# A change to a kernel

A Trainium2 kernel in Tile for eight cores. Each change is traced through the code before it is run; then its result is given, and at the end why.

## The inputs

From the reference program:

~~~python
D_MODEL = 1024
BATCH = 1
SEQ = 2048
DEPTH = 1
CHUNK = 64
N_META = 16
HEAD_DIM = 64
A_HEADS = 8
A_KV_HEADS = 2
A_WINDOW = 128
A_WINDOW_CHUNKS = A_WINDOW // CHUNK
B_HEADS = 8
B_KV_RANK = 128
IDX_HEADS = 8
IDX_DIM = 64
TOPK_MAX = 256
B_Q_BLOCK = 64
D_FF = -(-8 * D_MODEL // (3 * 256)) * 256
DEEPNORM_ALPHA = (2 * DEPTH) ** 0.25
DEEPNORM_BETA = (8 * DEPTH) ** -0.25
A_Q = A_HEADS * HEAD_DIM
A_KV = A_KV_HEADS * HEAD_DIM
B_Q = B_HEADS * HEAD_DIM
IN_COLS = (A_Q, A_KV, A_KV, B_Q, B_KV_RANK, IDX_HEADS * IDX_DIM, IDX_DIM, IDX_HEADS, 2 * D_MODEL)
IN_WIDTH = sum(IN_COLS)
kernel_name = "hybrid_swa_sink_dsa_gated_deepnorm"
_drawn_inputs = setup_float32
def setup_float32(seed: int = 0) -> dict:
    key = jax.random.key(0)
    ks = jax.random.split(key, 24)
    def nrm(k, shape, scale):
        return jax.random.normal(k, shape, jnp.float32) * scale
    beta = DEEPNORM_BETA
    return {
        "x": nrm(ks[0], (BATCH, SEQ, D_MODEL), 1.0),
        "meta_tokens": nrm(ks[1], (N_META, D_MODEL), 1.0),
        "ln0_g": 1.0 + nrm(ks[2], (D_MODEL,), 0.02),
        "ln0_b": nrm(ks[3], (D_MODEL,), 0.02),
        "w_in": nrm(ks[4], (DEPTH, D_MODEL, IN_WIDTH), D_MODEL ** -0.5),
        "b_gate": nrm(ks[5], (DEPTH, 2 * D_MODEL), 0.02),
        "kv_norm_g": 1.0 + nrm(ks[6], (DEPTH, B_KV_RANK), 0.02),
        "w_uk": nrm(ks[7], (DEPTH, B_HEADS, B_KV_RANK, HEAD_DIM), B_KV_RANK ** -0.5),
        "w_uv": nrm(ks[8], (DEPTH, B_HEADS, B_KV_RANK, HEAD_DIM), B_KV_RANK ** -0.5),
        "k_idx_g": 1.0 + nrm(ks[9], (DEPTH, IDX_DIM), 0.02),
        "k_idx_b": nrm(ks[10], (DEPTH, IDX_DIM), 0.02),
        "sinks": nrm(ks[11], (DEPTH, A_HEADS), 0.5),
        "w_o_a": nrm(ks[12], (DEPTH, A_Q, D_MODEL), A_Q ** -0.5 * beta),
        "w_o_b": nrm(ks[13], (DEPTH, B_Q, D_MODEL), B_Q ** -0.5 * beta),
        "w_out": nrm(ks[14], (DEPTH, D_MODEL, D_MODEL), D_MODEL ** -0.5 * beta),
        "ln1_g": 1.0 + nrm(ks[15], (DEPTH, D_MODEL), 0.02),
        "ln1_b": nrm(ks[16], (DEPTH, D_MODEL), 0.02),
        "w_ff_gate": nrm(ks[17], (DEPTH, D_MODEL, D_FF), D_MODEL ** -0.5),
        "w_ff_up": nrm(ks[18], (DEPTH, D_MODEL, D_FF), D_MODEL ** -0.5),
        "w_ff_down": nrm(ks[19], (DEPTH, D_FF, D_MODEL), D_FF ** -0.5 * beta),
        "ln2_g": 1.0 + nrm(ks[20], (DEPTH, D_MODEL), 0.02),
        "ln2_b": nrm(ks[21], (DEPTH, D_MODEL), 0.02),
    }
def setup_float32(seed=0):
    import zlib
    import numpy as np
    out = dict(_drawn_inputs(seed))
    spreads = {}
    factors = {'meta_tokens': 8.0,
     'b_gate': 8.0,
     'kv_norm_g': 8.0,
     'k_idx_g': 5.134,
     'k_idx_b': 6.364,
     'sinks': 8.0,
     'ln1_g': 2.748,
     'ln1_b': 2.729,
     'ln2_g': 2.953,
     'ln2_b': 2.749}
    for name, (base, spread) in spreads.items():
        noise = np.random.default_rng([zlib.crc32(name.encode()), seed]).standard_normal(out[name].shape)
        drawn = base * np.exp(spread * noise) if base else spread * noise
        out[name] = __import__('jax').numpy.asarray(drawn.astype(out[name].dtype))
    for name, factor in factors.items():
        out[name] = (out[name] * factor).astype(out[name].dtype)
    return out
def setup_inputs():
    return {k: jnp.asarray(v).astype(jnp.bfloat16) for k, v in setup_float32(0).items()}
~~~

## The kernel

This version passes the check below. Parts that the changes do not touch are left out, as marked.

~~~python
from contextlib import ExitStack
import numpy as np
import concourse.bass as bass
import concourse.tile as tile
from concourse import mybir
# ... lines 6 to 12 stand in the diff
GROUPS = [list(range(8))]
NIT = 10
TOPK = 256
NEG = -1.0e30
ALPHA = 2.0 ** 0.25
DFF = 2816
SLOPE = [2.0 ** -(h + 1) for h in range(8)]
def input_shard_spec():
    return {}
UNIT = 2.0 ** -100
C_ROW, C_KOWN, C_MASK, C_SWA, C_QSC, C_PW, C_I8, C_END = 0, 8, 264, 520, 936, 940, 956, 972
def _ncols(r, t):
    return (r if t == 0 else 15 - r) * 128 + 144
def _tables():
    tb = np.zeros((8, 128, C_END), np.float32)
    p = np.arange(128)
    for c in range(8):
        for t in range(2):
# ... lines 31 to 47 left out
            for half in range(2):
                n = n_all - (64 if half == 0 else 0)
                chi = np.sqrt(max(n_all / TOPK - 1.0, 0.0))
                clo = np.sqrt(max(n_all / max(n - TOPK + 1, 1) - 1.0, 0.0))
                r = slice(64 * half, 64 * half + 64)
                tb[c, r, C_ROW + t] = 0.5 * (chi + clo) * 1.01
                tb[c, r, C_ROW + 2 + t] = 0.5 * (chi - clo)
                tb[c, r, C_ROW + 4 + t] = NEG * 0.1 if n <= TOPK else -NEG
        for j in range(4):
            tb[c, :64, C_QSC + j] = 0.125 / SLOPE[2 * j]
            tb[c, 64:, C_QSC + j] = 0.125 / SLOPE[2 * j + 1]
# ... lines 59 to 65 stand in the diff
        live.sort(key=lambda e: e[2] / e[1])
        e = live[0]
        try:
            next(e[0])
            e[2] += 1
        except StopIteration:
            live.remove(e)
def _chain(*gens):
    for g in gens:
        yield from g
def kernel(tc: tile.TileContext, ins: dict, outs: list) -> None:
    nc = tc.nc
    V, S, G, PE, Y = nc.vector, nc.scalar, nc.gpsimd, nc.tensor, nc.sync
# ... lines 79 to 85 stand in the diff
    pids = {e: h.partition_id() for e, h in ((E.PE, PE), (E.DVE, V), (E.Activation, S), (E.Pool, G))}
    pids[E.SP] = pid
    x = ins["x"][0, :, :]
    w_in = ins["w_in"][0, :, :].rearrange("(kb p) c -> p kb c", p=128)
    es = ExitStack()
    with es:
        cp = es.enter_context(tc.tile_pool(name="const", bufs=1))
        wp = es.enter_context(tc.tile_pool(name="w8k", bufs=4))
# ... lines 94 to 96 left out
        e1pool = tc.tile_pool(name="early1", bufs=1)
        e1 = e1pool.__enter__()
        def big():
            return ps.tile([128, 1024], F32, tag="big", bufs=2, name="big")
        def trb():
            return ps.tile([128, 1024], BF, tag="tr", bufs=2, name="trb")
        def trf():
            return ps.tile([128, 512], F32, tag="tr", bufs=2, name="trf")
        def acc():
            return ps.tile([128, 512], F32, tag="acc", bufs=2, name="acc")
        def accb():
            return ps.tile([128, 1024], BF, tag="acc", bufs=2, name="accb")
# ... lines 109 to 112 left out
        def v8(w, kb=8):
            return w[:].rearrange("p (kb c) -> p kb c", kb=kb)
        xo = [e1.tile([128, 1024], BF, name=f"xo{t}") for t in range(2)]
        xh = e1.tile([128, 1024], BF, name="xh")
        xm = e1.tile([16, 1024], BF, name="xm")
        prm = e1.tile([18, 128], BF, name="prm")
        idf = cp.tile([128, 128], F32, name="idf")
        idb = cp.tile([128, 128], BF, name="idb")
# ... lines 121 to 127 stand in the diff
        bg = e2.tile([1, 2048], BF, name="bg")
        sinkb = e2.tile([128, 8], BF, name="sinkb")
        lng = e1.tile([128, 1024], BF, name="lng")
        lnb = e1.tile([128, 1024], BF, name="lnb")
        ln1g = cp.tile([128, 1024], BF, name="ln1g")
        ln1b = cp.tile([128, 1024], BF, name="ln1b")
        Y.dma_start(xo[0][:], x[bass.ds(pid * 128, 128), :])
        S.dma_start(prm[0:8, :], ins["ln0_g"][:].rearrange("(k p) -> k p", p=128))
        S.dma_start(prm[8:16, :], ins["ln0_b"][:].rearrange("(k p) -> k p", p=128))
        G.dma_start(idf[:], id_d[:, :])
        Y.dma_start(xo[1][:], x[bass.ds((15 - pid) * 128, 128), :])
        for i in range(2):
            S.dma_start(prm[16:17, 64 * i:64 * i + 64], ins["k_idx_g"][:, :])
            S.dma_start(prm[17:18, 64 * i:64 * i + 64], ins["k_idx_b"][:, :])
        for q in range(2):
            Y.dma_start(wlat[:, 4 * q:4 * q + 4, :], w_in[:, 4 * q:4 * q + 4, 1280:1992])
        Y.dma_start(kvg[:], ins["kv_norm_g"][0, :].partition_broadcast(128))
        Y.dma_start(xh[:64, :], x[bass.ds(((pid * 2 + 31) % 32) * 64, 64), :])
# ... lines 146 to 169 stand in the diff
            st = cp.tile([128, nch, 6], F32, tag="bst", bufs=4, name="bst")
            w = width // nch
            for i in range(nch):
                V.bn_stats(st[:n, i, :], src[:n, i * w:(i + 1) * w])
            mv = cp.tile([128, 2], F32, tag="bmv", bufs=8, name="bmv")
            V.bn_aggr(mv[:n, :], st[:n, :, :].rearrange("p a b -> p (a b)"))
            return mv
        hTh = e2.tile([128, 8, 416], BF, name="hTh")
        hTl = e1.tile([128, 8, 272], BF, name="hTl")
        h_tok = [cp.tile([128, 1024], F32, name=f"xn{t}") for t in range(2)]
        gb = cp.tile([128, 18], F32, name="gb")
        gate_scr = cp.tile([1, 16], BF, name="gate_scr")
        def normalized(src, n, xn):
            mv = ln_stats(src, n, 1024)
            rs = cp.tile([128, 1], F32, tag="rsd", bufs=8, name="rsd")
            rstd_of(rs[:n, :], mv[:n, 1:2], 1e-5)
            nb = cp.tile([128, 1], F32, tag="nb", bufs=8, name="nb")
            V.scalar_tensor_tensor(nb[:n, :], mv[:n, 0:1], -1.0, rs[:n, :], ALU.mult, ALU.mult)
            S.activation(xn[:n, :], src[:n, :], AF.Identity, bias=nb[:n, :], scale=rs[:n, :])
        def ln0_own(t):
            pt = big()
            hf = e1.tile([128, 8, 128], F32, tag="hf", bufs=2, name="hf")
            for kb in range(8):
                PE.transpose(pt[:, kb * 128:(kb + 1) * 128], h_tok[t][:, kb * 128:(kb + 1) * 128], idf[:])
            for kb in range(8):
                S.activation(hf[:, kb, :], pt[:, kb * 128:(kb + 1) * 128], AF.Identity, bias=gb[:, 8 + kb:9 + kb], scale=gb[:, kb:kb + 1])
                if kb % 4 == 3:
                    k4 = slice(kb - 3, kb + 1)
                    hh = hTh[:, k4, t * 128:(t + 1) * 128]
                    V.tensor_copy(hh, hf[:, k4, :])
                    V.tensor_sub(hTl[:, k4, t * 128:(t + 1) * 128], hf[:, k4, :], hh)
        def ln0_rest():
            xnh = e1.tile([128, 1024], F32, tag="xnh", name="xnh")
            normalized(xh, 128, xnh)
            pt = big()
            for kb in range(8):
                PE.transpose(pt[:, kb * 128:(kb + 1) * 128], xnh[:, kb * 128:(kb + 1) * 128], idf[:])
# ... lines 207 to 216 stand in the diff
            for kb in range(8):
                PE.transpose(pm[:, kb * 16:(kb + 1) * 16], xnm[:, kb * 128:(kb + 1) * 128], idf[:16, :16])
            hm = e1.tile([128, 8, 16], F32, name="hm")
            V.tensor_tensor(hm[:], pm[:, 0:128].rearrange("p (k c) -> p k c", k=8), gb[:, 0:8].unsqueeze(2).to_broadcast([128, 8, 16]), ALU.mult)
            V.tensor_tensor(hm[:], hm[:], gb[:, 8:16].unsqueeze(2).to_broadcast([128, 8, 16]), ALU.add)
            V.tensor_copy(hTh[:, :, 320:336], hm[:])
            V.tensor_sub(hTl[:, :, 256:272], hm[:], hTh[:, :, 320:336])
# ... lines 224 to 228 left out
        def latent(t):
            meta = t == 2
            n = 16 if meta else 128
            ch, cl = (320, 256) if meta else (t * 128, t * 128)
            pt = acc()
            for (o, w0, w1) in ((128, 640, 712), (0, 0, 128)):
                for i in range(16):
                    lh = hTh[:, i, ch:ch + n] if i < 8 else hTl[:, i - 8, cl:cl + n]
                    PE.matmul(pt[:n, o:o + w1 - w0], lh, wlat[:, i % 8, w0:w1], start=(i == 0), stop=(i == 15))
            mv = ln_stats(pt[:, 128:192], n, 64)
            rk = cp.tile([128, 1], F32, tag="rsd", bufs=8, name="rsd")
# ... lines 240 to 248 stand in the diff
            V.scalar_tensor_tensor(cdst, pt[:n, 0:128], rs[:n, :], kvg[:n, :], ALU.mult, ALU.mult)
            if not meta:
                V.tensor_scalar(wsc[t][:], pt[:, 192:200], 8 ** -0.5 * 64 ** -0.5, None, ALU.mult)
            pk = trf()
            PE.transpose(pk[:, :n], kn[:n, :, :].rearrange("p a b -> p (a b)"), idf[:n, :n])
            dst = (lambda i: mmeta[:, i, :]) if meta else (lambda i: mine[t][:, i, :])
            kf = e1.tile([128, 128], F32, tag="kf", bufs=2, name="kf")
            V.tensor_scalar(kf[:, :n], pk[:, :n], gb[:, 16:17], gb[:, 17:18], ALU.mult, ALU.add)
            V.tensor_copy(dst(0), kf[:, :n])
            V.tensor_sub(dst(1), kf[:, :n], dst(0))
            pc = trb()
            PE.transpose(pc[:, :n], cdst, idb[:n, :n])
            S.copy(dst(2), pc[:, :n])
# ... lines 262 to 276 stand in the diff
        def latent_queries():
            pt = accb()
            for m in range(4):
# ... lines 280 to 298 stand in the diff
        kaT = e2.tile([128, 400], BF, name="kaT")
        ksw = e2.tile([128, 400], BF, name="ksw")
        va = e2.tile([128, 2, 2, 128], BF, name="va")
        qaT = e2.tile([128, 4, 2, 128], BF, name="qaT")
        oaT = [cp.tile([128, 4, 128], BF, name=f"oaT{t}") for t in range(2)]
        gt = [cp.tile([128, 2048], BF, name=f"gt{t}") for t in range(2)]
        def window_proj():
            V.tensor_copy(sinkf[:], sinkb[:])
            V.tensor_scalar(nsink[:], sinkb[:], -1.0, None, ALU.mult)
            pt = acc()
            for kb in range(8):
                PE.matmul(pt[:, :400], wqkv[:, kb, 512:640], hTh[:, kb, 0:400], start=(kb == 0), stop=(kb == 7))
            S.copy(kaT[:], pt[:, :400])
            for i in range(2):
                Y.dma_start(ksw[64 * i:64 * i + 64, :], kaT[64 - 64 * i:128 - 64 * i, :])
            yield
            for t in range(2):
                pt = acc()
                for e in range(2):
                    n = 128 if e == 0 else 80
                    c0 = t * 128 if e == 0 else 256 + 64 * t
                    for kb in range(8):
                        PE.matmul(pt[:n, e * 128:(e + 1) * 128], hTh[:, kb, c0:c0 + n], wqkv[:, kb, 640:768], start=(kb == 0), stop=(kb == 7))
# ... lines 322 to 333 stand in the diff
                wgv = v8(wload(w_in[:, :, 1992 + cchunk * 512:1992 + (cchunk + 1) * 512], v8))
                for t in range(2):
                    pt = acc()
                    for kb in range(8):
                        PE.matmul(pt[:], hTh[:, kb, t * 128:t * 128 + 128], wgv[:, kb, :], start=(kb == 0), stop=False)
                    PE.matmul(pt[:], ones1[:, :], bg[:, cchunk * 512:(cchunk + 1) * 512], start=False, stop=True)
                    S.activation(gt[t][:, cchunk * 512:(cchunk + 1) * 512], pt[:], AF.Tanh, scale=0.5)
                    yield
        def window_attn(t, tp):
            nmx = tp.tile([128, 8], F32, tag="nmx", bufs=2, name="nmx")
            sm = tp.tile([128, 8], F32, tag="sm", bufs=2, name="sm")
# ... lines 345 to 390 left out
        def window_out():
            woav = v8(wload(ins["w_o_a"][0, :, :].rearrange("(m p) c -> p m c", p=128), lambda w: v8(w, 4)), 4)
            for t in range(2):
                for half in range(2):
                    pt = acc()
                    for m in range(4):
                        PE.matmul(pt[:], oaT[t][:, m, :], woav[:, m, half * 512:(half + 1) * 512], start=(m == 0), stop=(m == 3))
# ... lines 398 to 404 stand in the diff
                    normalized(xo[t], 128, h_tok[t])
                V.tensor_copy(idb[:], idf[:])
                pp0 = trb()
                PE.transpose(pp0[:, 0:18], prm[:, :], idb[:18, :18])
                V.tensor_copy(gb[:], pp0[:, 0:18])
                for t in range(2):
                    ln0_own(t)
                for t in range(2):
                    latent(t)
                    cc.remote_dma_broadcast_einops(
                        every[t][:].rearrange("p r a b -> p r (a b)"), mine[t][:].rearrange("p a b -> p (a b)"),
                        remote_sem=cc.sems[t], repeat="R p f -> S p R f")
# ... lines 417 to 428 stand in the diff
        obT = [cp.tile([128, 4, 128], BF, name=f"obT{t}") for t in range(2)]
        h1T = cp.tile([128, 8, 256], BF, name="h1T")
# ... lines 431 to 436 stand in the diff
                self.S = [s_all[:, off[t]:off[t] + self.N[t]] for t in range(2)]
                self.base = self.S
                self.sums = [ap.tile([128, 4], F32, name=f"sums{t}") for t in range(2)]
            def blocks(self, t):
                if t == 0:
                    return [(0, j) for j in range(self.me)]
# ... lines 443 to 469 left out
            def groups(self, t):
                N = self.N[t]
                return [(c, min(1024, N - c)) for c in range(0, N, 1024)]
            def index(self, t):
                St = self.S[t]
                kh, kl = self.segments(t, 0), self.segments(t, 1)
                own0 = self.N[t] - 144
                ng = len(self.groups(t))
                for m in range(4):
                    for gi, (g0, gw) in enumerate(self.groups(t)):
                        pts = [big(), big()] if gw > 16 else [trf(), trf()]
                        for si, (c, n, rh) in enumerate(kh):
                            if not (g0 <= c < g0 + gw):
                                continue
                            rl = kl[si][2]
                            for step, (lq, rr) in enumerate(((qih, rh), (qil, rh), (qih, rl))):
                                for i in range(2):
                                    r = slice(64 * i, 64 * i + 64)
                                    PE.matmul(pts[i][:, c - g0:c - g0 + n], lq[r, m, t, :], rr[r], start=(step == 0), stop=(step == 2))
                        for i in range(2):
                            h = 2 * m + i
                            rl_ = self.ap.tile([128, 1024], F32, tag="lg", bufs=2, name="relu")
                            S.activation(rl_[:, :gw], pts[i][:, :gw], AF.Relu)
                            wh = wsc[t][:, h:h + 1]
                            dst = St[:, g0:g0 + gw]
                            if h == 0:
                                for (c, n, kn) in self.pieces(t):
                                    lo, hi = max(c, g0), min(c + n, g0 + gw)
                                    if lo >= hi:
                                        continue
                                    if c == own0:
                                        V.tensor_scalar(St[:, lo:hi], rl_[:, lo - g0:hi - g0], wh, None, ALU.mult)
                                    else:
                                        V.scalar_tensor_tensor(St[:, lo:hi], rl_[:, lo - g0:hi - g0], wh, kn[:, lo - c:hi - c], ALU.mult, ALU.add)
                            elif h < 7:
                                V.scalar_tensor_tensor(dst, rl_[:, :gw], wh, dst, ALU.mult, ALU.add)
                            else:
                                V.scalar_tensor_tensor(dst, rl_[:, :gw], wh, dst, ALU.mult, ALU.add, accum_out=self.sums[t][:, gi:gi + 1])
                        yield
            def threshold(self, tiles):
                ap, Ns = self.ap, self.N
                sc = {}
                def g(nm, t, w=1):
                    if (nm, t) not in sc:
                        sc[nm, t] = ap.tile([128, w], F32, name=f"{nm}{t}")
                    return sc[nm, t]
                for t in tiles:
                    junk = ap.tile([128, 2064], BF, tag="pexp", bufs=2, name="junk")
                    S.activation(junk[:, :Ns[t]], self.S[t], AF.Square, accum_out=g("sq", t)[:])
                for t in tiles:
                    ng = len(self.groups(t))
# ... lines 521 to 535 left out
                for it in range(NIT):
                    for t in tiles:
                        j1 = ap.tile([128, 2064], BF, tag="pexp", bufs=2, name="junk")
# ... lines 539 to 545 left out
                    for t in tiles:
                        V.scalar_tensor_tensor(g("tt", t)[:], g("u", t)[:], g("steps", t)[:, it:it + 1], g("tt", t)[:], ALU.mult, ALU.add)
                    yield
                for t in tiles:
                    St, N = self.S[t], Ns[t]
                    hi, lo, ch, jj, fl, th, m8 = g("hi", t), g("lo", t), g("ch", t), g("jj", t), g("fl", t), g("th", t), g("m8", t, 16)
                    last = g("steps", t)[:, NIT:NIT + 1]
# ... lines 553 to 562 stand in the diff
                        cand2 = ap.tile([128, 2064], F32, tag="lg", bufs=2, name="cand2")
                        V.match_replace(cand2[:, :N], m8[:, 0:8], cand[:, :N], 4.0 * NEG)
                        V.max(m8[:, 8:16], cand2[:, :N])
                        nm = 16
# ... lines 567 to 573 stand in the diff
                        V.scalar_tensor_tensor(self.base[t][:, c:c + n], St[:, c:c + n], th[:, 0:1], kn, ALU.is_lt, ALU.add)
                    yield
            def all_visible(self, t):
                for (c, n, kn) in self.pieces(t):
                    dst = self.base[t][:, c:c + n]
                    if n == 128 and c == self.N[t] - 144:
# ... lines 580 to 630 stand in the diff
                V.tensor_tensor(ob[:], on[:], rc[:].unsqueeze(2).to_broadcast([128, 8, 64]), ALU.mult)
                p3 = trb()
# ... lines 633 to 638 stand in the diff
            rs = cp.tile([128, 1], F32, tag="rsd", bufs=8, name="rsd")
            rstd_of(rs[:], mv[:, 1:2], 1e-5)
            V.tensor_scalar(src[:], src[:], mv[:, 0:1], rs[:], ALU.subtract, ALU.mult)
            V.tensor_tensor(src[:], src[:], gb_[:], ALU.mult)
            V.tensor_tensor(dst[:], src[:], bb_[:], ALU.add)
        def mix_out(t, tp):
            wobv = v8(wload(ins["w_o_b"][0, :, :].rearrange("(m p) c -> p m c", p=128), lambda w: v8(w, 4)), 4)
            mixb = tp.tile([128, 1024], BF, tag="mixb", name="mixb")
            for half in range(2):
                pt = acc()
                for m in range(4):
                    PE.matmul(pt[:], obT[t][:, m, :], wobv[:, m, half * 512:(half + 1) * 512], start=(m == 0), stop=(m == 3))
                hs = slice(half * 512, half * 512 + 512)
                mf = tp.tile([128, 512], F32, tag="mf", bufs=1, name="mf")
                V.scalar_tensor_tensor(mf[:], gt[t][:, 1024 + half * 512:1024 + half * 512 + 512], 1.0, pt[:], ALU.add, ALU.mult)
                V.tensor_add(mixb[:, hs], mf[:], gt[t][:, hs])
                yield
            mixT = tp.tile([128, 8, 128], BF, tag="hT", name="mixT")
            p4 = accb()
            for kb in range(8):
                PE.transpose(p4[:, kb * 128:(kb + 1) * 128], mixb[:, kb * 128:(kb + 1) * 128], idb[:])
            S.activation(mixT[:].rearrange("p kb q -> p (kb q)"), p4[:], AF.Copy, scale=0.5)
            yield
            h1 = h_tok[t]
            for half in range(2):
                hs = slice(half * 512, half * 512 + 512)
                wov = v8(wload(ins["w_out"][0, :, hs].rearrange("(kb p) c -> p kb c", p=128), v8))
                pt = acc()
                for kb in range(8):
                    PE.matmul(pt[:], mixT[:, kb, :], wov[:, kb, :], start=(kb == 0), stop=(kb == 7))
                V.scalar_tensor_tensor(h1[:, hs], h1[:, hs], ALPHA, pt[:], ALU.mult, ALU.add)
                yield
            hb = tp.tile([128, 1024], BF, tag="mixb", name="hb")
            layer_norm(h1, hb, ln1g, ln1b)
            yield
            p4 = accb()
            for kb in range(8):
                PE.transpose(p4[:, kb * 128:(kb + 1) * 128], hb[:, kb * 128:(kb + 1) * 128], idb[:])
            S.copy(h1T[:, :, t * 128:(t + 1) * 128], p4[:].rearrange("p (kb q) -> p kb q", kb=8))
            V.tensor_scalar(h1[:], hb[:], ALPHA, None, ALU.mult)
            yield
        e1pool.__exit__(None, None, None)
        Y.dma_start(ln1g[:], ins["ln1_g"][0, :].partition_broadcast(128))
        Y.dma_start(ln1b[:], ins["ln1_b"][0, :].partition_broadcast(128))
        for me in tc.Switch(pids, 8):
# ... lines 684 to 699 stand in the diff
            wdr = ins["w_ff_down"][0, :, :].rearrange("(b p) c -> p b c", p=128)
            wgr = ins["w_ff_gate"][0, :, :].rearrange("(kb p) c -> p kb c", p=128)
            wur = ins["w_ff_up"][0, :, :].rearrange("(kb p) c -> p kb c", p=128)
            ln2g = fp.tile([128, 1024], BF, name="ln2g")
# ... lines 704 to 711 stand in the diff
                nb = 4 if q < 5 else 2
                n = nb * 128
                c0 = q * 512
                view = lambda w: w[:, :8 * n].rearrange("p (kb c) -> p kb c", kb=8)
                wgv = view(wload(wgr[:, :, c0:c0 + n], view))
                wuv_ = view(wload(wur[:, :, c0:c0 + n], view))
                for i2 in range(0, nb, 2):
                    pg = big()
                    pgate, pup = pg[:, 0:512], pg[:, 512:1024]
                    for dst, wv in ((pgate, wgv), (pup, wuv_)):
                        for i in range(2):
                            for kb in range(8):
                                PE.matmul(dst[:, i * 256:(i + 1) * 256], wv[:, kb, (i2 + i) * 128:(i2 + i + 1) * 128], h1T[:, kb, :], start=(kb == 0), stop=(kb == 7))
                    th = fp.tile([128, 512], F32, tag="fth", bufs=2, name="fth")
                    S.activation(th[:], pgate, AF.Tanh, scale=0.5)
# ... lines 727 to 733 stand in the diff
                    pd = acc() if t == 0 else trf()
                    for blk in range(22):
                        PE.matmul(pd[:], ffT[:, blk, t * 128:(t + 1) * 128], wd[:, blk, half * 512:(half + 1) * 512], start=(blk == 0), stop=(blk == 21))
                    hs = slice(half * 512, half * 512 + 512)
                    V.tensor_add(h1[:, hs], h1[:, hs], pd[:])
                o = fp.tile([128, 1024], BF, tag=("mixb", "hT")[t], name="fo")
                layer_norm(h1, o, ln2g, ln2b)
# ... lines 741 to 745 left out
~~~

## The check

Each version is built for the chip and then run in the instruction-level simulator with its race detector on. The run must end, and the outputs must be finite and agree with the reference within bounds. A version can fail by a data race, a semaphore race, a deadlock, NaN or inf, wrong values, a read of memory that it has not written, or a refusal by the build. The simulator fills memory that was never written with NaN and refuses most reads of bytes that still belong to an earlier tile. Tile gives a tile its slot at its first write; tiles of one tag take their slots in the order in which the code first writes them, while other ready work may be reordered; a deadlock over slots is found when the kernel is built.

## Change 1, to the kernel above

~~~diff
--- before.py
+++ after.py
@@ -6,7 +6,6 @@
 from concourse.kernels.custom_comms.mesh import tile_mesh_allgather_device
 BF = mybir.dt.bfloat16
 F32 = mybir.dt.float32
-I16 = mybir.dt.int16
 ALU = mybir.AluOpType
 AF = mybir.ActivationFunctionType
 PSUM = bass.MemoryType.PSUM
@@ -59,7 +58,7 @@
         tb[c, :, C_PW:C_PW + 16] = 2.0 ** -np.arange(16, dtype=np.float32)
         tb[c, :, C_I8:C_I8 + 16] = np.arange(1, 17, dtype=np.float32)
     kpos = np.concatenate([16 + 128 * j + p for j in list(range(8)) + [15 - r for r in range(1, 8)]] + [np.arange(16)])
-    return tb, kpos.astype(np.int16)
+    return tb, kpos.astype(np.float64)
 def _weave(*gens):
     live = [[g, n, 0] for g, n in gens]
     while live:
@@ -79,7 +78,7 @@
     out = outs[0]
     tb_np, kpos_np = _tables()
     tb_d = nc.inline_tensor(tb_np)
-    kpos_d = nc.inline_tensor(kpos_np.reshape(1, -1))
+    kneg_d = nc.inline_tensor((kpos_np.reshape(1, -1) * -UNIT).astype(np.float32))
     id_d = nc.inline_tensor(np.eye(128, dtype=np.float32))
     E = mybir.EngineType
     pid = Y.partition_id()
@@ -121,7 +120,7 @@
         wlat = e1.tile([128, 8, 712], BF, name="wlat")
         wqkv = e2.tile([128, 8, 1280], BF, name="wqkv")
         tb = cp.tile([128, C_END], F32, name="tb")
-        kpi = e1.tile([128, 1936], I16, name="kpi")
+        kneg = cp.tile([128, 1936], F32, name="kneg")
         kvg = cp.tile([128, 128], BF, name="kvg")
         wuk = e2.tile([128, 8, 64], BF, name="wuk")
         wuv = cp.tile([128, 8, 64], BF, name="wuv")
@@ -146,24 +145,19 @@
         Y.dma_start(xh[64:, :], x[bass.ds((29 - pid * 2) * 64, 64), :])
         Y.dma_start(xm[:], ins["meta_tokens"][:, :])
         Y.dma_start(tb[:], tb_d[bass.ds(pid, 1), :, :].squeeze(0))
-        Y.dma_start(kpi[:], kpos_d[0, :].partition_broadcast(128))
+        Y.dma_start(kneg[:], kneg_d[0, :].partition_broadcast(128))
         Y.dma_start(wuk[:], ins["w_uk"][0, :, :, :].rearrange("h r d -> r h d"))
-        for q in range(4):
-            Y.dma_start(wqkv[:, 2 * q:2 * q + 2, :], w_in[:, 2 * q:2 * q + 2, 0:1280])
-        Y.dma_start(bg[:], ins["b_gate"][:, :])
-        Y.dma_start(sinkb[:], ins["sinks"][0, :].partition_broadcast(128))
-        Y.dma_start(lng[:], ins["ln0_g"][:].partition_broadcast(128))
-        Y.dma_start(lnb[:], ins["ln0_b"][:].partition_broadcast(128))
-        Y.dma_start(wuv[:], ins["w_uv"][0, :, :, :].rearrange("h r d -> r h d"))
+        for q in range(2):
+            Y.dma_start(wqkv[:, 4 * q:4 * q + 4, :], w_in[:, 4 * q:4 * q + 4, 0:1280])
         halfc = cp.tile([128, 2], F32, name="halfc")
         V.memset(halfc[:, 0:1], -0.5)
         V.memset(halfc[:, 1:2], 0.5)
         ones1 = cp.tile([1, 128], BF, name="ones1")
         V.memset(ones1[:], 1.0)
-        def rstd_of(dst, var_ap, eps, mul=None):
+        def rstd_of(dst, var_ap, eps):
+            n = var_ap.shape[0]
             tmp = cp.tile([128, 1], F32, tag="rs", bufs=4, name="rs")
-            n = var_ap.shape[0]
-            G.tensor_scalar(tmp[:n, :], var_ap, 1.0 if mul is None else mul, eps, ALU.mult, ALU.add)
+            V.tensor_scalar(tmp[:n, :], var_ap, eps, None, ALU.add)
             G.tensor_tensor(dst, tmp[:n, :], halfc[:n, 0:1], ALU.pow)
         def ln_stats(src, n, width):
             nch = max(width // 512, 1)
@@ -207,10 +201,7 @@
             for kb in range(8):
                 dst = hTh[:, kb, 256:416].rearrange("p (a b) -> p a b", a=2)[:, :, 0:64]
                 src = pt[:, kb * 128:(kb + 1) * 128].rearrange("p (a b) -> p a b", a=2)
-                if kb % 2:
-                    S.activation(dst, src, AF.Identity, bias=gb[:, 8 + kb:9 + kb], scale=gb[:, kb:kb + 1])
-                else:
-                    V.tensor_scalar(dst, src, gb[:, kb:kb + 1], gb[:, 8 + kb:9 + kb], ALU.mult, ALU.add)
+                S.activation(dst, src, AF.Identity, bias=gb[:, 8 + kb:9 + kb], scale=gb[:, kb:kb + 1])
             xnm = e1.tile([16, 1024], F32, tag="xnm", name="xnm")
             normalized(xm, 16, xnm)
             pm = trf()
@@ -240,9 +231,9 @@
             rstd_of(rk[:n, :], mv[:n, 1:2], 1e-5)
             junk = e1.tile([128, 128], BF, tag="lj", bufs=2, name="lj")
             ss = cp.tile([128, 1], F32, tag="ss", bufs=4, name="ss")
-            S.activation(junk[:n, :], pt[:n, 0:128], AF.Square, accum_out=ss[:n, :])
+            S.activation(junk[:n, :], pt[:n, 0:128], AF.Square, scale=128 ** -0.5, accum_out=ss[:n, :])
             rs = cp.tile([128, 1], F32, tag="rsd", bufs=8, name="rsd")
-            rstd_of(rs[:n, :], ss[:n, :], 1e-6, mul=1.0 / 128)
+            rstd_of(rs[:n, :], ss[:n, :], 1e-6)
             kn = e1.tile([128, 2, 64], F32, tag="kn", bufs=2, name="kn")
             V.tensor_scalar(kn[:n, :, :], pt[:n, 128:192].unsqueeze(1).to_broadcast([n, 2, 64]), mv[:n, 0:1], rk[:n, :], ALU.subtract, ALU.mult)
             cdst = cmeta[:, :] if meta else mine[t][:, 3, :]
@@ -262,15 +253,17 @@
         qih = cp.tile([128, 4, 2, 128], BF, name="qih")
         qil = cp.tile([128, 4, 2, 128], BF, name="qil")
         def index_queries():
+            pt = big()
             for m in range(4):
-                pt = acc()
-                o = pt[:, 0:256]
+                o = pt[:, m * 256:(m + 1) * 256]
                 for i in range(16):
                     hs = hTh if i < 8 else hTl
                     PE.matmul(o, wlat[:, i % 8, 128 + m * 128:256 + m * 128], hs[:, i % 8, 0:256], start=(i == 0), stop=(i == 15))
-                qd = qih[:, m, :, :].rearrange("p t c -> p (t c)")
-                S.copy(qd, o)
-                V.tensor_sub(qil[:, m, :, :].rearrange("p t c -> p (t c)"), o, qd)
+                if m % 2:
+                    hf = slice(512 * (m // 2), 512 * (m // 2) + 512)
+                    qd = qih[:, m - 1:m + 1, :, :].rearrange("p m t c -> p (m t c)")
+                    S.copy(qd, pt[:, hf])
+                    V.tensor_sub(qil[:, m - 1:m + 1, :, :].rearrange("p m t c -> p (m t c)"), pt[:, hf], qd)
         wukT = e2.tile([128, 4, 128], BF, name="wukT")
         qbT = e2.tile([128, 4, 2, 128], BF, name="qbT")
         qlT = cp.tile([128, 8, 2, 128], BF, name="qlT")
@@ -280,19 +273,22 @@
                 PE.transpose(pt[:, m * 128:(m + 1) * 128], wuk[:, 2 * m:2 * m + 2, :].rearrange("p h d -> p (h d)"), idb[:])
             V.tensor_copy(wukT[:].rearrange("p m r -> p (m r)"), pt[:, 0:512])
             yield
+            for m in range(0, 4, 2):
+                pt = acc()
+                for i in range(2):
+                    for kb in range(8):
+                        PE.matmul(pt[:, 256 * i:256 * i + 256], wqkv[:, kb, 768 + (m + i) * 128:896 + (m + i) * 128], hTh[:, kb, 0:256], start=(kb == 0), stop=(kb == 7))
+                S.copy(qbT[:, m:m + 2, :, :].rearrange("p m t c -> p (m t c)"), pt[:])
+                yield
             for m in range(4):
-                pt = acc()
-                o = pt[:, 0:256]
-                for kb in range(8):
-                    PE.matmul(o, wqkv[:, kb, 768 + m * 128:896 + m * 128], hTh[:, kb, 0:256], start=(kb == 0), stop=(kb == 7))
-                S.copy(qbT[:, m, :, :].rearrange("p t c -> p (t c)"), o)
-                yield
+                pq = acc()
                 for i in range(2):
                     h = 2 * m + i
-                    pq = acc()
                     r = slice(64 * i, 64 * i + 64)
-                    PE.matmul(pq[:, 0:256], wukT[r, m, :], qbT[r, m, :, :], start=True, stop=True)
-                    S.activation(qlT[:, h, :, :].rearrange("p t c -> p (t c)"), pq[:, 0:256], AF.Copy, scale=-0.125 * UNIT / SLOPE[h])
+                    PE.matmul(pq[:, 256 * i:256 * i + 256], wukT[r, m, :], qbT[r, m, :, :], start=True, stop=True)
+                for i in range(2):
+                    h = 2 * m + i
+                    S.activation(qlT[:, h, :, :].rearrange("p t c -> p (t c)"), pq[:, 256 * i:256 * i + 256], AF.Copy, scale=-0.125 * UNIT / SLOPE[h])
                 yield
         sinkf = e2.tile([128, 8], F32, name="sinkf")
         nsink = e2.tile([128, 8], F32, name="nsink")
@@ -322,12 +318,14 @@
                 S.copy(va[:, t, 0, :], pt[:, 0:128])
                 S.copy(va[:80, t, 1, :], pt[:80, 128:256])
                 yield
-            for j in range(4):
+            for j0 in range(0, 4, 2):
                 pt = acc()
-                o = pt[:, 0:256]
-                for kb in range(8):
-                    PE.matmul(o, wqkv[:, kb, j * 128:(j + 1) * 128], hTh[:, kb, 0:256], start=(kb == 0), stop=(kb == 7))
-                S.activation(qaT[:, j, :, :].rearrange("p t c -> p (t c)"), o, AF.Copy, scale=tb[:, C_QSC + j:C_QSC + j + 1])
+                for j in (j0, j0 + 1):
+                    o = pt[:, 256 * (j - j0):256 * (j - j0) + 256]
+                    for kb in range(8):
+                        PE.matmul(o, wqkv[:, kb, j * 128:(j + 1) * 128], hTh[:, kb, 0:256], start=(kb == 0), stop=(kb == 7))
+                for j in (j0, j0 + 1):
+                    S.activation(qaT[:, j, :, :].rearrange("p t c -> p (t c)"), pt[:, 256 * (j - j0):256 * (j - j0) + 256], AF.Copy, scale=tb[:, C_QSC + j:C_QSC + j + 1])
                 yield
         def gates():
             for cchunk in range(4):
@@ -398,7 +396,6 @@
                     hs = slice(half * 512, half * 512 + 512)
                     V.scalar_tensor_tensor(gt[t][:, hs], gt[t][:, hs], 1.0, pt[:], ALU.add, ALU.mult)
                     yield
-        kneg = cp.tile([128, 1936], F32, name="kneg")
         with tc.manual_schedule(engines={E.Pool, E.SP}):
             with tc.collective(replica_groups=GROUPS, shared_outs=[every[0][:], every[1][:]], sems=2) as cc:
                 for t in range(2):
@@ -417,12 +414,14 @@
                 index_queries()
                 ln0_rest()
                 latent(2)
-                G.tensor_scalar(kneg[:], kpi[:], -UNIT, None, ALU.mult)
                 for t in range(2):
                     cc.wait_inc(cc.sems[t], 16, acquire=[every[t][:]])
             Y.dma_start(gate_scr[:], every[1][0:1, 0, 0, 0:16])
-        for _ in _chain(latent_queries(), window_proj()):
-            pass
+            Y.dma_start(bg[:], ins["b_gate"][:, :])
+            Y.dma_start(sinkb[:], ins["sinks"][0, :].partition_broadcast(128))
+            Y.dma_start(lng[:], ins["ln0_g"][:].partition_broadcast(128))
+            Y.dma_start(lnb[:], ins["ln0_b"][:].partition_broadcast(128))
+            Y.dma_start(wuv[:], ins["w_uv"][0, :, :, :].rearrange("h r d -> r h d"))
         for t in range(2):
             G.tensor_tensor(h_tok[t][:], h_tok[t][:], lng[:], ALU.mult)
             G.tensor_tensor(h_tok[t][:], h_tok[t][:], lnb[:], ALU.add)
@@ -431,6 +430,7 @@
         class Core:
             def __init__(self, me, ap):
                 self.me, self.ap = me, ap
+                self.done = [False, False]
                 self.N = [_ncols(me, t) for t in range(2)]
                 off = [0, self.N[0]]
                 s_all = ap.tile([128, 2208], F32, name="scores")
@@ -553,10 +553,12 @@
                     V.tensor_add(hi[:], g("tt", t)[:], last)
                     V.tensor_sub(lo[:], g("tt", t)[:], last)
                     cand = ap.tile([128, 2064], F32, tag="lg", bufs=2, name="cand")
-                    V.tensor_scalar(cand[:, :N], St, hi[:, 0:1], 0.0, ALU.is_ge, ALU.add, accum_out=ch[:])
-                    V.scalar_tensor_tensor(cand[:, :N], cand[:, :N], 3.0 * NEG, St, ALU.mult, ALU.add)
-                    V.tensor_scalar(jj[:], ch[:], -1.0, float(TOPK), ALU.mult, ALU.add)
+                    junk = ap.tile([128, 2064], BF, tag="pexp", bufs=2, name="junk")
+                    S.activation(junk[:, :N], St, AF.Sign, bias=hi[:, 0:1], scale=-1.0, accum_out=ch[:])
+                    V.tensor_scalar(cand[:, :N], St, hi[:, 0:1], 3.0 * NEG, ALU.is_ge, ALU.mult)
+                    V.tensor_tensor(cand[:, :N], cand[:, :N], St, ALU.add)
                     V.max(m8[:, 0:8], cand[:, :N])
+                    V.tensor_scalar(jj[:], ch[:], 0.5, TOPK - 0.5 * N, ALU.mult, ALU.add)
                     yield
                     nm = 8
                     if t == 0:
@@ -567,7 +569,9 @@
                     i8 = tb[:, C_I8:C_I8 + 16]
                     V.scalar_tensor_tensor(fl[:], jj[:], nm + 0.5, lo[:], ALU.is_gt, ALU.mult)
                     oh, oh2 = g("oh", t, 16), g("oh2", t, 16)
-                    V.tensor_scalar(oh[:, :nm], i8[:, :nm], jj[:, 0:1], None, ALU.is_equal)
+                    V.tensor_scalar(lo[:], jj[:], -1.0, None, ALU.add)
+                    V.tensor_scalar(oh[:, :nm], i8[:, :nm], jj[:, 0:1], None, ALU.is_le)
+                    V.scalar_tensor_tensor(oh[:, :nm], i8[:, :nm], lo[:, 0:1], oh[:, :nm], ALU.is_gt, ALU.mult)
                     V.tensor_tensor_reduce(oh2[:, :nm], oh[:, :nm], m8[:, :nm], 1.0, fl[:, 0:1], ALU.mult, ALU.add, th[:])
                     V.tensor_tensor(th[:], th[:], tb[:, C_ROW + 4 + t:C_ROW + 5 + t], ALU.min)
                     for (c, n, kn) in self.pieces(t):
@@ -580,51 +584,65 @@
                         V.scalar_tensor_tensor(dst, tb[:, C_MASK + 128 * t:C_MASK + 128 * t + 128], -1.0, kn, ALU.is_lt, ALU.add)
                     else:
                         V.tensor_copy(dst, kn)
-            def attend(self, t):
+            def attend(self):
+                late = None
+                for t in range(2):
+                    sm = self.ap.tile([128, 8], F32, name=f"smb{t}")
+                    on = self.ap.tile([128, 8, 64], F32, tag="on", bufs=2, name="on")
+                    for h in range(8):
+                        pe = yield from self.logits(t, h, sm)
+                        if late is not None:
+                            yield from self.context(*late)
+                        late = (t, h, pe, sm, on)
+                yield from self.context(*late)
+            def logits(self, t, h, sm):
                 ap, N, base = self.ap, self.N[t], self.base[t]
                 kc = self.segments(t, 2)
+                lg = ap.tile([128, 2064], F32, tag="lg", bufs=2, name="lg")
+                nm = ap.tile([128, 4], F32, tag="nmb", bufs=3, name="nmb")
+                gl = self.groups(t)
+                for gi, (g0, gw) in enumerate(gl):
+                    pt = big() if gw > 16 else acc()
+                    for (c, n, rh) in kc:
+                        if g0 <= c < g0 + gw:
+                            PE.matmul(pt[:, c - g0:c - g0 + n], qlT[:, h, t, :], rh, start=True, stop=True)
+                    init = 3.0e38 if gi == 0 else nm[:, gi - 1:gi]
+                    V.tensor_tensor_reduce(lg[:, g0:g0 + gw], pt[:, :gw], base[:, g0:g0 + gw], SLOPE[h] / UNIT, init, ALU.add, ALU.min, nm[:, gi:gi + 1])
+                pe = ap.tile([128, 2064], BF, tag="pexp", bufs=2, name="pexp")
+                ng = len(gl)
+                S.activation(pe[:, :N], lg[:, :N], AF.Exp, bias=nm[:, ng - 1:ng], scale=-1.0, accum_out=sm[:, h:h + 1])
+                yield
+                return pe
+            def context(self, t, h, pe, sm, on):
+                ap = self.ap
                 cb = [(every[e][:, j, 3, :], 128) for (e, j) in self.blocks(t)]
                 cb += [(mine[t][:, 3, :], 128), (cmeta[:, :], 16)]
-                sm = ap.tile([128, 8], F32, name=f"smb{t}")
-                on = ap.tile([128, 8, 64], F32, tag="on", bufs=2, name="on")
-                for h in range(8):
-                    lg = ap.tile([128, 2064], F32, tag="lg", bufs=2, name="lg")
-                    nm = ap.tile([128, 4], F32, tag="nmb", bufs=3, name="nmb")
-                    gl = self.groups(t)
-                    for gi, (g0, gw) in enumerate(gl):
-                        pt = big() if gw > 16 else trf()
-                        for (c, n, rh) in kc:
-                            if g0 <= c < g0 + gw:
-                                PE.matmul(pt[:, c - g0:c - g0 + n], qlT[:, h, t, :], rh, start=True, stop=True)
-                        init = 3.0e38 if gi == 0 else nm[:, gi - 1:gi]
-                        V.tensor_tensor_reduce(lg[:, g0:g0 + gw], pt[:, :gw], base[:, g0:g0 + gw], SLOPE[h] / UNIT, init, ALU.add, ALU.min, nm[:, gi:gi + 1])
-                        yield
-                    pe = ap.tile([128, 2064], BF, tag="pexp", bufs=2, name="pexp")
-                    ng = len(gl)
-                    S.activation(pe[:, :N], lg[:, :N], AF.Exp, bias=nm[:, ng - 1:ng], scale=-1.0, accum_out=sm[:, h:h + 1])
-                    pT = ap.tile([128, 17, 128], BF, tag="pT", bufs=2, name="pT")
-                    nb = len(cb)
-                    for b0 in range(0, nb, 8):
-                        pp = trb()
-                        nblk = min(8, nb - b0)
-                        for i in range(nblk):
-                            kk = cb[b0 + i][1]
-                            PE.transpose(pp[:kk, i * 128:(i + 1) * 128], pe[:, (b0 + i) * 128:(b0 + i) * 128 + kk], idb[:])
-                        full = nblk - (1 if b0 + nblk == nb else 0)
-                        cuts = [(0, full, 128)] if full else []
-                        if full < nblk:
-                            cuts.append((full, nblk, 16))
-                        for (i0, i1, kk) in cuts:
-                            dst = pT[:kk, b0 + i0:b0 + i1, :].rearrange("p b q -> p (b q)")
-                            (V.tensor_copy if b0 == 0 else S.copy)(dst, pp[:kk, i0 * 128:i1 * 128])
-                    pc = trf()
-                    for i, (cv, kk) in enumerate(cb):
-                        PE.matmul(pc[:, 0:128], cv, pT[:kk, i, :], start=(i == 0), stop=(i == nb - 1))
-                    cx = ap.tile([128, 128], BF, tag="cx", bufs=2, name="cx")
-                    V.tensor_copy(cx[:], pc[:, 0:128])
-                    PE.matmul(pc[:, 128:192], cx[:], wuv[:, h, :], start=True, stop=True)
-                    S.copy(on[:, h, :], pc[:, 128:192])
-                    yield
+                pT = ap.tile([128, 17, 128], BF, tag="pT", bufs=2, name="pT")
+                nb = len(cb)
+                for b0 in range(0, nb, 8):
+                    pp = trb()
+                    nblk = min(8, nb - b0)
+                    for i in range(nblk):
+                        kk = cb[b0 + i][1]
+                        PE.transpose(pp[:kk, i * 128:(i + 1) * 128], pe[:, (b0 + i) * 128:(b0 + i) * 128 + kk], idb[:])
+                    full = nblk - (1 if b0 + nblk == nb else 0)
+                    cuts = [(0, full, 128)] if full else []
+                    if full < nblk:
+                        cuts.append((full, nblk, 16))
+                    for (i0, i1, kk) in cuts:
+                        dst = pT[:kk, b0 + i0:b0 + i1, :].rearrange("p b q -> p (b q)")
+                        (V.tensor_copy if b0 == 0 else S.copy)(dst, pp[:kk, i0 * 128:i1 * 128])
+                yield
+                pc = acc()
+                for i, (cv, kk) in enumerate(cb):
+                    PE.matmul(pc[:, 0:128], cv, pT[:kk, i, :], start=(i == 0), stop=(i == nb - 1))
+                cx = ap.tile([128, 128], BF, tag="cx", bufs=2, name="cx")
+                V.tensor_copy(cx[:], pc[:, 0:128])
+                PE.matmul(pc[:, 128:192], cx[:], wuv[:, h, :], start=True, stop=True)
+                S.copy(on[:, h, :], pc[:, 128:192])
+                yield
+                if h < 7:
+                    return
                 rc = ap.tile([128, 8], F32, tag="rcb", bufs=2, name="rcb")
                 V.reciprocal(rc[:], sm[:])
                 ob = ap.tile([128, 8, 64], BF, tag="ob", bufs=1, name="ob")
@@ -633,6 +651,7 @@
                 for m in range(4):
                     PE.transpose(p3[:, m * 128:(m + 1) * 128], ob[:, 2 * m:2 * m + 2, :].rearrange("p h d -> p (h d)"), idb[:])
                 V.tensor_copy(obT[t][:].rearrange("p m q -> p (m q)"), p3[:, 0:512])
+                self.done[t] = True
                 yield
         def layer_norm(src, dst, gb_, bb_):
             mv = ln_stats(src, 128, 1024)
@@ -684,16 +703,16 @@
             apool = tc.tile_pool(name=f"attn{me}", bufs=1, reuse_waits="tile")
             ap = apool.__enter__()
             core = Core(me, ap)
-            fill = _chain(window_attn(0, ap), window_attn(1, ap), gates(), window_out())
+            fill = _chain(latent_queries(), window_proj(), window_attn(0, ap), window_attn(1, ap), gates(), window_out())
             tiles = [1] if me == 0 else [0, 1]
             if me == 0:
                 core.all_visible(0)
             n_idx = 4 * sum(len(core.groups(t)) for t in tiles)
-            _weave((_chain(*[core.index(t) for t in tiles], core.threshold(tiles)), n_idx + 15), (fill, 28))
-            for _ in core.attend(0):
-                pass
-            n_att = 8 * (len(core.groups(1)) + 1)
-            _weave((core.attend(1), n_att), (mix_out(0, ap), 7))
+            _weave((_chain(*[core.index(t) for t in tiles], core.threshold(tiles)), n_idx + 15), (fill, 40))
+            att = core.attend()
+            while not core.done[0]:
+                next(att)
+            _weave((att, 20), (mix_out(0, ap), 7))
             apool.__exit__(None, None, None)
         e2pool.__exit__(None, None, None)
         with tc.tile_pool(name="ffn", bufs=1, side="right", reuse_waits="tile") as fp:
@@ -704,8 +723,8 @@
             ln2b = fp.tile([128, 1024], BF, name="ln2b")
             wd = fp.tile([128, 22, 1024], BF, name="wd")
             ffT = fp.tile([128, 22, 256], BF, name="ffT")
-            G.dma_start(ln2g[:], ins["ln2_g"][0, :].partition_broadcast(128))
-            G.dma_start(ln2b[:], ins["ln2_b"][0, :].partition_broadcast(128))
+            sp_order = ExitStack()
+            sp_order.enter_context(tc.manual_schedule(engines={E.SP}))
             for _ in mix_out(1, fp):
                 pass
             for q in range(6):
@@ -727,7 +746,11 @@
                     u = fp.tile([128, 512], F32, tag="fu", bufs=2, name="fu")
                     V.scalar_tensor_tensor(u[:], th[:], 1.0, pup, ALU.add, ALU.mult)
                     V.scalar_tensor_tensor(ffT[:, q * 4 + i2:q * 4 + i2 + 2, :].rearrange("p b q -> p (b q)"), u[:], 0.5, pgate, ALU.mult, ALU.mult)
+                if q == 0:
+                    Y.dma_start(ln2g[:], ins["ln2_g"][0, :].partition_broadcast(128))
+                    Y.dma_start(ln2b[:], ins["ln2_b"][0, :].partition_broadcast(128))
                 Y.dma_start(wd[:, q * 4:q * 4 + nb, :], wdr[:, q * 4:q * 4 + nb, :])
+            sp_order.close()
             for t in range(2):
                 h1 = h_tok[t]
                 for half in range(2):
~~~

### Trace

1. The diff, hunk by hunk.
   - `I16` goes; `kpos` becomes float64; `kneg_d` holds `-UNIT * kpos` as fp32.
   - `kpi` (e1, int16) is replaced by `kneg` (const pool, fp32), loaded by DMA. The later `kneg` allocation and its Pool multiply go.
   - The `wqkv` load uses two DMAs. The `bg`, `sinkb`, `lng`, `lnb` and `wuv` loads move after the collective.
   - `rstd_of` does its add on VectorE; the 1/128 moves into the Square's `scale`.
   - `ln0_rest` uses ScalarE for every `kb`.
   - `index_queries` uses one `big` tile, drained per 512 columns.
   - `latent_queries` packs two 256-column results into each `acc` bank, for both `qbT` and `qlT`.
   - `window_proj` packs `qaT` the same way.
   - `threshold` counts through `AF.Sign`; the one-hot becomes two comparisons.
   - `attend` is split into `logits` and `context`, software-pipelined. The `trf` uses there become `acc`.
   - `latent_queries` and `window_proj` move into the Switch's `fill`; the weave counts change.
   - The FFN gets a manual SP order, and `ln2g`/`ln2b` load on SP after q = 0.

2. `kneg`. Is it written before its first read? `Y.dma_start(kneg[:], kneg_d[0, :].partition_broadcast(128))` writes all 1936 columns. `kpos` has 15*128+16 = 1936 entries, so the shape fits. The magnitude is about 2000 * 2^-100, a normal fp32 number. `kneg` was already in the const pool, so that pool does not grow from it, and e1 loses 3872 bytes per partition. No fault in this part.

3. Moved loads. The five DMAs follow `Y.dma_start(gate_scr[:], every[1]...)` on SP. That DMA waits for the gathered data, which depends on `mine` and the broadcasts. Do those need any of the five tiles? `latent` uses `wlat`, `kvg`, `gb` and `hTh`; none of the five. The first readers, `G.tensor_tensor(h_tok[t][:], h_tok[t][:], lng[:], ...)`, `sinkf`, the gates and `context`, all come later in the code, so Tile sees write before read.

4. `rstd_of`. `V.tensor_scalar(tmp[:n, :], var_ap, eps, None, ALU.add)` reads an SBUF `mv` or `ss` column; the power then reads the SBUF `tmp` on Pool. Square with scale 128^-0.5 sums x²/128, which is what `mul=1.0 / 128` gave. `ln0_rest`: dst and src are both [128, 2, 64], and bias and scale are [128, 1]. These values agree.

5. `index_queries`. `big` is 4096 bytes per partition, two banks. m=0 writes columns 0:256 and m=1 writes 256:512, both in bank 0; m=2 and m=3 use bank 1. Does m=1's `start` harm m=0? Group 0 has already finished its 16 matmuls, and clearing bits keeps the data. Every operand spans all 128 partitions, so no row tiling occurs. At m=1, `S.copy(qd, pt[:, hf])` is followed by a subtract that reads `qd`, so the two PSUM readers are ordered. The order (m t c) matches the columns.

6. `qbT` in `latent_queries`. m=0: `pt[:, 0:256]` takes weight columns 768:896, and `pt[:, 256:512]` takes 896:1024. m=2 gives 1024:1152 and 1152:1280. Contraction is over 128 partitions each time; the groups run one after the other. Same shape of argument for `qaT`: j0=0 and 2, full-height `wqkv` and `hTh`.

7. `qlT` in `latent_queries`. The new lines are `pq = acc()` once per m, then `r = slice(64 * i, 64 * i + 64)` and `PE.matmul(pq[:, 256 * i:256 * i + 256], wukT[r, m, :], qbT[r, m, :, :], start=True, stop=True)`.
   - For m=0, i=0: the operands lie on partitions 0-63, K = 64, and the output is columns 0:256, bytes 0-1023 of the bank.
   - For i=1: the operands lie on partitions 64-127, K = 64, and the output is columns 256:512, bytes 1024-2047 of the same 2 KiB bank, across all four quadrants.
   - Is anything between the two matmuls? No: the activations are now in a second `for i in range(2)` loop. The older code took `pq = acc()` inside the inner loop, so each i had a bank of its own.

8. Do two such matmuls overlap? The Trainium skill's tensor-engine page says the row position comes from the operands' start partition, and that matmuls on distinct row groups run concurrently, starting about 4 ns apart. In-order start and end therefore does not keep their writes apart, since each streams 256 columns. The PSUM page says different row tiles must not access one bank at once, that the chip does not arbitrate, and that two row tiles of one mode in one bank × quadrant raise `PSUM_COLLISION`. Disjoint columns do not help, because the conflict is per bank.

9. Does something else order them? Both are matmuls on PE, so Tile gives them queue order only. Neither reads the other's output: i=0 and i=1 read different partitions of `wukT` and `qbT`, all ready since the preceding copies. No semaphore separates them. The pair repeats for m = 0..3 in every Switch branch. `index` has the same row split but keeps `pts = [big(), big()]`, one tile per i. The suspicion stands: an unordered access of one bank from two row tiles.

10. `threshold`. `ch` = count(St < hi) − count(St > hi). With no ties, 0.5*ch + 256 − 0.5*N = 256 − count(St ≥ hi), the old `jj`. A tie gives a half; `i8 <= jj` with `i8 > jj - 1` still picks one entry. `fl` reads `lo` before `lo` is overwritten. `ch` is fp32, and `cand` has the former values. Values hold.

11. `attend`. `logits(h)` writes a `pexp` slot while `pe` of h−1 is still held: two slots, two live tiles. `context(h-1)` runs before `logits(h+1)` needs a slot. At the turn, logits(1,0) precedes context(0,7); after that context `done[0]` is set, so `mix_out(0)` starts with `obT[0]` written. `on` has two slots for t=0 and 1. Every `acc`, `trb` and `big` tile is consumed before its generator yields. No cycle of slots is visible.

12. Switch and FFN. `qlT`, `qaT`, `va` and `kaT` are now written in `fill`; the weave exhausts `fill` before `attend`, and `_chain` puts both before `window_attn`. In the FFN, SP order puts the loads for q before `wd` for q. A later weight load waits for matmuls of an earlier q, which need only loads already issued. `ln2g`/`ln2b` precede the last `layer_norm`.

13. Weighing. The only fault found is in step 7: paired K=64 matmuls on row tiles 0 and 64 write one `pq` bank with nothing between them. It is met early in each branch's filler, before attention. It would be reported as a PSUM bank conflict rather than as wrong values at the end. The forecast is a failure by data race; the remaining doubt is how strictly the simulator treats two row tiles in one bank.

Verdict before the run: it fails with a data race (chance of passing: 17 in 100).

### Result

The version failed with a data race.

~~~text
concourse.bass_interp.WorkerRaceCondition: Worker process crashed during simulation: 1 (exit code 1), 2 (exit code 1), 3 (exit code 1), 4 (exit code 1), 5 (exit code 1), 6 (exit code 1), 7 (exit code 1), 8 (exit code 1)
Worker 1 raised bass_rust.PsumBankConflict: PSUM bank conflict (core 0): PE WRITE(acc_714) and the earlier PE WRITE(acc_714) both use PSUM bank 6, partitions 0-31, and nothing orders them: the earlier instruction is PE instruction #509 and engine PE is only synchronized with PE instructions through #427. PSUM collision: two Tensor Engine matmuls from different row tiles (stationary operands at SBUF partitions 0 and 64, tiling mode 64x128) write the same PSUM bank quadrant (partitions 0-127 and 0-127) without ordering. The PE array runs different row tiles of one tiling mode concurrently; on tr [cut]
Prior Instruction I-715 :  PE Matmult wait:S[Activation_88]>=67 out=[dt.float32@acc_714_set:[[512, 128], [1, 256]]] in=[dt.bfloat16@qbT_184_set:[[1024, 64], [1, 256]], dt.bfloat16@wukT_183_set:[[512, 64], [1, 128]]] start_tensor_calc=True stop_tensor_calc=True tile_size=(64, 128) tile_position=(0, 0) ldweights=False  layer=timed_kernel
Current Instruction I-716 :  PE Matmult out=[dt.float32@acc_714_set+256:[[512, 128], [1, 256]]] in=[dt.bfloat16@qbT_184_set+65536:[[1024, 64], [1, 256]], dt.bfloat16@wukT_183_set+32768:[[512, 64], [1, 128]]] start_tensor_calc=True stop_tensor_calc=True tile_size=(64, 128) tile_position=(64, 0) ldweights=False  update:S[PE_88]+=2 layer=timed_kernel
Prior Instruction Traceback:
File "kernel.py", line 711, in kernel
_weave((_chain(*[core.index(t) for t in tiles], core.threshold(tiles)), n_idx + 15), (fill, 40))
File "kernel.py", line 68, in _weave
next(e[0])
File "kernel.py", line 74, in _chain
yield from g
~~~

## Trying a fix

Steps 7 to 9 found it: I-715 at tile_position (0, 0) and I-716 at (64, 0) write acc_714, bank 6, unordered. The repair keeps row tiles in separate banks; pairing two m of one i does so and keeps the packing. No other printed place has the slip.

~~~diff
--- before.py
+++ after.py
@@ -281,13 +281,13 @@
                 S.copy(qbT[:, m:m + 2, :, :].rearrange("p m t c -> p (m t c)"), pt[:])
                 yield
-            for m in range(4):
+            for b in range(4):
                 pq = acc()
-                for i in range(2):
-                    h = 2 * m + i
-                    r = slice(64 * i, 64 * i + 64)
-                    PE.matmul(pq[:, 256 * i:256 * i + 256], wukT[r, m, :], qbT[r, m, :, :], start=True, stop=True)
-                for i in range(2):
-                    h = 2 * m + i
-                    S.activation(qlT[:, h, :, :].rearrange("p t c -> p (t c)"), pq[:, 256 * i:256 * i + 256], AF.Copy, scale=-0.125 * UNIT / SLOPE[h])
+                i, m0 = b % 2, b - b % 2
+                r = slice(64 * i, 64 * i + 64)
+                for k in range(2):
+                    PE.matmul(pq[:, 256 * k:256 * k + 256], wukT[r, m0 + k, :], qbT[r, m0 + k, :, :], start=True, stop=True)
+                for k in range(2):
+                    h = 2 * (m0 + k) + i
+                    S.activation(qlT[:, h, :, :].rearrange("p t c -> p (t c)"), pq[:, 256 * k:256 * k + 256], AF.Copy, scale=-0.125 * UNIT / SLOPE[h])
                 yield
         sinkf = e2.tile([128, 8], F32, name="sinkf")
~~~

Both matmuls into one `pq` now use the same row tile, so queue order suffices; the other row tile writes another `acc` slot, and a reused slot waits for its ScalarE readers. The four passes write heads 0 and 2, 1 and 3, 4 and 6, 5 and 7, once each. PSUM space and yield count are unchanged. The remaining risk is a second fault in the later attention, threshold or feed-forward changes, which this early stop hid. Chance of passing: 84 in 100.

The patched version passed the check.

The run confirms that pairing two `m` of one `i` closes the race; the patched version was not run on a chip. The patch cures the fault: both writers of one `pq` share a row tile, and the change's two results per bank and four yields remain. An ordering between the two row tiles would also have been a repair; none is added here, and no part of the change is given up. The run accepted the other hunks together, so none is proven alone. No printed line shows another place to mend.

## Why change 1 failed

The deciding rule, stated by the message and by the skill's PSUM page, is that different row tiles of one tiling mode may not write one bank quadrant unordered. Before the change, `pq = acc()` inside the inner loop protected these lines by giving each `i` its own bank.

A chip would be harmed: the PSUM page measured `PSUM_COLLISION`, status 1004, for such writes at four or more fp32 columns; here there are 256.

The trace in hindsight. The forecast was right, by the right cause. Steps 7 to 9 decided it: step 7 places both row tiles in one bank, step 8 supplies the rule and step 9 finds nothing that orders them. The doubt about how strictly the simulator treats two row tiles is settled: it stops the run. The patched version settles, for the simulator only and for all the hunks together, that the new slot order, the moved loads and the `Sign` count are accepted.

To carry over. When a change packs several matmul outputs into one PSUM tile, check the start partition of each matmul's operands: 64-partition slices at 0 and 64 are different row tiles. Where both, in one tiling mode, would write the same quadrant of one bank, give them separate banks or an ordering between them, even when their output columns are disjoint.
